# A change to a kernel

A Trainium2 kernel in Tile. Each change is traced through the code before it is run; then its result is given, and at the end why.

## The inputs

From the reference program:

~~~python
D_MODEL = 1024
BATCH = 1
SEQ = 256
DEPTH = 2
GRID_W = 64
CTX_LEN = 256
HEAD_DIM = 64
N_SLOTS = D_MODEL // HEAD_DIM
CONV_CH = D_MODEL // 2
CONV_W = 3
NA_HEADS = N_SLOTS // 2
NA_ROWS = 8
NA_COLS = 16
SWA_HEADS = N_SLOTS // 2
SWA_KV_HEADS = max(1, SWA_HEADS // 4)
SWA_WINDOW = 128
BLOCK = 128
DIFF_HEADS = N_SLOTS // 4
D_FF = 256 * math.ceil(8 * D_MODEL / 3 / 256)
N_EXPERTS = 8
TOP_K = 2
D_FF_EXPERT = D_FF // 2
ROPE_THETA = 10000.0
EPS = 1e-6
NEG = -1e30
N_EVEN = (DEPTH + 1) // 2
N_ODD = DEPTH // 2
NA_W = NA_HEADS * HEAD_DIM
EV_Q = 3 * CONV_CH + NA_W
EV_KV = 2 * NA_W
EV_OUT = CONV_CH + NA_W
C_Q = SWA_HEADS * HEAD_DIM
C_KV = SWA_KV_HEADS * HEAD_DIM
D_QK = DIFF_HEADS * 2 * HEAD_DIM
D_V = DIFF_HEADS * 2 * HEAD_DIM
OD_Q = C_Q + D_QK
OD_KV = 2 * C_KV + D_QK + D_V
OD_OUT = C_Q + D_V
NORM_EPS = 1e-6
D_FF_2 = 2816
CONV_CH_2 = 1024
CONV_WIDTH = 31
SSM_D_INNER = 1024
SSM_HEAD_DIM = 64
SSM_HEADS = SSM_D_INNER // SSM_HEAD_DIM
SSM_GROUPS = 2
def setup_inputs(seed=0):
    out = dict(first_inputs(seed))
    for name, value in second_inputs(seed + 1).items():
        if name != "x":
            out[name + "_2"] = value
    return out
def setup_inputs(seed=0):
    import zlib
    import numpy as np
    out = dict(_drawn_inputs(seed))
    spreads = {}
    factors = {'ev_q_g': 8.0,
     'ev_k_g': 8.0,
     'ev_rpb': 8.0,
     'od_cq_g': 8.0,
     'od_ck_g': 8.0,
     'od_sink': 8.0,
     'od_dq_g': 6.592,
     'od_dk_g': 3.808,
     'od_lam_q1': 2.892,
     'od_lam_k2': 4.086,
     'od_subln_g': 3.364,
     'conv_dw_b_2': 2.708,
     'conv_ln_b_2': 5.211,
     'ssm_conv_b_2': 3.173}
    for name, (base, spread) in spreads.items():
        noise = np.random.default_rng([zlib.crc32(name.encode()), seed]).standard_normal(out[name].shape)
        drawn = base * np.exp(spread * noise) if base else spread * noise
        out[name] = jnp.asarray(drawn.astype(out[name].dtype))
    for name, factor in factors.items():
        out[name] = (out[name] * factor).astype(out[name].dtype)
    return out
~~~

## The kernel

This version passes the check below. Parts that the changes do not touch are left out, as marked.

~~~python
import math
from collections import deque
from contextlib import ExitStack, nullcontext
import numpy as np
import concourse.bass as bass
import concourse.tile as tile
from concourse import mybir
from concourse._compat import with_exitstack
F32 = mybir.dt.float32
F32R = mybir.dt.float32r
I32 = mybir.dt.int32
AF = mybir.ActivationFunctionType
OP = mybir.AluOpType
AX = mybir.AxisListType
D = 1024
# ... lines 16 to 18 left out
C_ID, C_TRI, C_AFTER, C_BEFORE, C_IOTA, C_COL, C_TIE = 0, 128, 256, 384, 512, 640, 704
C_N = 768
# ... lines 21 to 27 left out
def shape_constants():
    p = np.arange(128)
    cm = np.zeros((128, C_N), np.float32)
# ... lines 31 to 37 left out
    c0 = np.clip(cq - 8, 0, 48)[:, None]
# ... lines 39 to 43 left out
    pos = np.stack([t // 64, t % 64], -1).astype(np.float32)
# ... lines 45 to 64 left out
class Side:
    def __init__(self, rate):
        self.rate, self.credit, self.tasks, self.posts = rate, 0.0, deque(), deque()
    def post(self, n, f):
        self.posts.append([n, f])
    def step(self):
# ... lines 71 to 81 left out
    def tick(self):
        self.credit += self.rate
        while self.credit >= 1.0:
            self.credit -= 1.0
            if not self.step():
                self.credit = 0.0
    def until(self, done):
        while not done() and self.step():
            pass
    def drain(self):
        while self.step():
            pass
class Prep:
    def __init__(self, net, src, scale, bias=None, name="x", late=False):
        self.net, self.src, self.scale, self.bias, self.name, self.late = net, src, scale, bias, name, late
        self.xs, self.done, self.o, self.rs = {}, set(), None, {}
# ... lines 98 to 100 left out
    def a(self, tt):
        if tt in self.xs or self.late:
            return
        n = self.net
        rs = self.norm(tt)
        x = n.t4([128, 1024], "xs")
        n.nc.vector.tensor_scalar(x, self.src(tt), rs, None, op0=OP.mult)
        self.xs[tt] = x
    def b(self, tt):
        if tt in self.done:
            return
        self.a(tt)
        self.done.add(tt)
        n = self.net
        if self.o is None:
            self.o = n.opnd(self.name)
        ts = slice(tt * 128, (tt + 1) * 128)
        x = self.src(tt) if self.late else self.xs.pop(tt)
# ... lines 119 to 121 left out
    def at(self, k, tt):
        ts = slice(tt * 128, (tt + 1) * 128)
        return self.o[0][:, k, ts], self.o[1][:, k, ts]
class Net:
    def __init__(self, ctx, tc, ins, out, stop=None):
        self.tc, self.nc, self.I, self.out, self.stop = tc, tc.nc, ins, out, stop
        E = ctx.enter_context
        self.cp = E(tc.tile_pool(name="cst", bufs=1))
        self.wr_p = E(tc.tile_pool(name="wr", bufs=3))
        self.wh_p = E(tc.tile_pool(name="wh", bufs=3))
        self.wl_p = E(tc.tile_pool(name="wl", bufs=3))
        self.a8_p = E(tc.tile_pool(name="a8", bufs=12))
        self.t4_p = E(tc.tile_pool(name="t4", bufs=4))
        self.t2_p = E(tc.tile_pool(name="t2", bufs=8))
        self.s_p = E(tc.tile_pool(name="small", bufs=20))
        self.ps_p = E(tc.tile_pool(name="ps", bufs=8, space=bass.MemoryType.PSUM))
# ... lines 138 to 143 stand in the diff
        for e in self.later:
            e[0] -= 1
        while self.later and self.later[0][0] <= 0:
            self.later.popleft()[1]()
        for s in self.sides:
            s.tick()
    def flush(self):
        while self.later:
            self.later.popleft()[1]()
    def a8(self, shape, dt, name):
        return self.a8_p.tile(shape, dt, name=name, tag="a8")
    def t4(self, shape, name, dt=F32):
        return self.t4_p.tile(shape, dt, name=name, tag="t4")
    def t2(self, shape, name, dt=F32):
        return self.t2_p.tile(shape, dt, name=name, tag="t2")
    def sm(self, n, name, dt=F32):
        tag, bufs = ("s8", 20) if n <= 8 else ("s32", 8)
        return self.s_p.tile([128, n], dt, name=name, tag=tag, bufs=bufs)
    def ps(self, shape, name):
        return self.ps_p.tile(shape, F32, name=name, tag="ps")
    def mm(self, out, lhsT, rhs, start=True, stop=True):
        self.nc.tensor.matmul(out, lhsT, rhs, start=start, stop=stop)
    def tr(self, out, in_):
        self.nc.tensor.transpose(out, in_, self.ident)
    def mm3(self, out, a, b, start, stop):
        self.mm(out, a[0], b[0], start, False)
        self.mm(out, a[0], b[1], False, False)
        self.mm(out, a[1], b[0], False, stop)
    def mm3s(self, out, a, b):
        ps = ((a[0], b[0]), (a[0], b[1]), (a[1], b[0]))
        return [lambda i=i, x=x, y=y: self.mm(out, x, y, i == 0, i == 2) for i, (x, y) in enumerate(ps)]
    def copy(self, out, in_, scale=1.0):
        self.nc.scalar.activation(out, in_, AF.Copy, scale=scale)
    def split(self, h, l, src):
        self.nc.scalar.activation(h, src, AF.Copy)
        self.split_op = self.nc.vector.tensor_sub(l, src, h.bitcast(F32))
    def split_scaled(self, h, l, src, scale):
        self.nc.scalar.activation(h, src, AF.Copy, scale=scale)
        self.split_op = self.nc.vector.scalar_tensor_tensor(l, src, scale, h.bitcast(F32), op0=OP.mult, op1=OP.subtract)
    def pin(self, **n):
        for kind, k in n.items():
            got = self.pinned[kind][:k]
            while len(got) < k:
# ... lines 187 to 192 stand in the diff
            return self.pinned[kind][i - 3][:, 0:shape[1] * shape[2]].rearrange("p (k c) -> p k c", k=shape[1])
        pool = {"r": self.wr_p, "h": self.wh_p, "l": self.wl_p}[kind]
        return pool.tile(shape, dt, name="w" + kind, tag="w")
    def unit(self, parts, kt, big=False):
        cols = sum(n for _, n in parts)
        raw = self.a8([128, kt, cols], F32, "wbr") if big else self.wtile("r", [128, kt, cols], F32)
        o = 0
        for ap, n in parts:
# ... lines 201 to 210 stand in the diff
                self.split(h[:, ks], l[:, ks], raw[:, ks])
        return h, l
    def wunit(self, parts, kt):
        return self.halves(self.unit(parts, kt))
    def wunits(self, parts, nk=8, step=4):
        return [self.wunit(parts(k * 128, min(k + step, nk) * 128), min(step, nk - k)) for k in range(0, nk, step)]
    def rsqrt(self, ss, n, scale, ss0=None):
        v = self.nc.vector
        x = self.sm(n, "rx")
        if ss0 is None:
            v.tensor_scalar(x, ss, scale, EPS, op0=OP.mult, op1=OP.add)
        else:
            x0 = self.sm(1, "rx0")
            v.tensor_scalar(x0, ss0, scale, EPS, op0=OP.mult, op1=OP.add)
            v.tensor_scalar(x, ss, scale, x0, op0=OP.mult, op1=OP.add)
        i = self.sm(n, "ri", I32)
        v.tensor_scalar(i, x.bitcast(I32), 1, None, op0=OP.logical_shift_right)
        y = self.sm(n, "ry")
# ... lines 229 to 231 left out
        else:
            x2 = self.sm(1, "rx2")
            v.tensor_scalar(x2, x, -0.5, None, op0=OP.mult)
            x = x2
        t = self.sm(n, "rt")
        for _ in range(3):
# ... lines 238 to 244 left out
    def sumsq(self, src, ss=None):
        ss = self.sm(1, "ssq") if ss is None else ss
        scr = self.t2([128, 512], "scr")
        self.nc.scalar.activation(scr[:, :src.free_size()], src, AF.Square, accum_out=ss)
        return ss
    def rms(self, halves, scale=1.0 / D):
        a, b = [self.sumsq(x) for x in halves]
        return self.rsqrt(b, 1, scale, a)
    def consts(self):
        nc, I = self.nc, self.I
        self.cm = self.cp.tile([128, C_N], F32, name="cm")
        nc.sync.dma_start(self.cm[:, 0:128], I["k_cm"][:, 0:128])
        self.ident = self.cm[:, C_ID:C_ID + 128]
# ... lines 258 to 272 left out
        nc, I = self.nc, self.I
        o = 0
        for name, sel, n in rows:
# ... lines 276 to 298 left out
    def v(self, name, sel, k, n=1):
# ... lines 300 to 305 left out
        for k0 in range(0, nk, per):
            kn = min(per, nk - k0)
            p = self.ps([128, kn, nt], "tp")
# ... lines 309 to 329 left out
    def block(self, out, lhs, tt, us, cs=slice(None), ks=None, first=True, last=True):
        step = us[0][0].shape[1]
# ... lines 332 to 337 left out
    def swiglu(self, lhs, nff, w1, w2, ntt, done, enter=None, lead=1, tail=2, pre=None, rs=None):
# ... lines 339 to 341 left out
        acc, hid, hh, w2u, pairs = {}, {}, {}, {}, {}
        def units(i):
            c0, n = chunks[i]
            return self.wunits(lambda r0, r1: w1(r0, r1, c0, n))
        def first(i, tt, us):
            n = chunks[i][1]
            p = self.ps([128, 2 * n], "gu")
            self.block(p, lhs, tt, us)
            g = self.t2([128, n], "sg")
            if rs is None:
                nc.scalar.activation(g, p[:, 0:n], AF.Silu)
                nc.vector.tensor_mul(g, g, p[:, n:2 * n])
            else:
                nc.scalar.activation(g, p[:, 0:n], AF.Silu, scale=rs[tt])
                nc.vector.scalar_tensor_tensor(g, p[:, n:2 * n], rs[tt], g, op0=OP.mult, op1=OP.mult)
            hid[i, tt] = g
        def turn(i):
            kt = chunks[i][1] // 128
            tp = self.ps([128, kt, ntt * 128], "ht")
            for tt in range(ntt):
                g = hid.pop((i, tt))
                for k in range(kt):
                    self.tr(tp[:, k, tt * 128:(tt + 1) * 128], g[:, k * 128:(k + 1) * 128])
            if ntt == 2:
                if i // 2 not in pairs:
                    pairs[i // 2] = self.a8([128, 2, 2, 2, 256], F32R, "hid")
                h, l = (pairs[i // 2][:, i % 2, j, 0:kt] for j in range(2))
            else:
                h, l = (self.t2([128, kt, 128], "hh", F32R) for j in range(2))
            self.split(h, l, tp)
            hh[i] = (h, l)
        def second(i, tt):
            c0, n = chunks[i]
            kt = n // 128
            if i not in w2u:
                w2u[i] = self.wunit([(w2[c0:c0 + n, :], 1024)], kt)
            h, l = hh[i]
            ts = slice(tt * 128, (tt + 1) * 128)
            for half in range(2):
                if i == 0:
                    acc[tt, half] = self.ps([128, 512], "acc")
                cs = slice(half * 512, half * 512 + 512)
                for k in range(kt):
                    self.mm3(acc[tt, half], (h[:, k, ts], l[:, k, ts]), (w2u[i][0][:, k, cs], w2u[i][1][:, k, cs]),
                             c0 + k == 0, c0 // 128 + k == nkt - 1)
                if c0 + n == nff:
                    done(tt, half, acc[tt, half])
            self.tick()
# ... lines 390 to 393 left out
        for tt in range(ntt):
# ... lines 395 to 413 left out
        for tt in range(1, ntt):
            for i in range(max(0, n_ - tail), n_):
                second(i, tt)
    def silu_c(self):
        nc, I = self.nc, self.I
# ... lines 419 to 423 left out
        self.sc = self.cp.tile([128, 8, 2], F32, name="sc")
# ... lines 425 to 428 left out
    def ada_raw(self, c, big=True):
        raw = []
# ... lines 431 to 436 left out
    def ada_rows(self, raw, between=lambda: None, hold=None):
# ... lines 438 to 533 left out
        ss = self.sm(nh * len(ps), "hss")
# ... lines 535 to 538 left out
        rs = self.rsqrt(ss, nh * len(ps), 1.0 / 64)
# ... lines 540 to 544 left out
    def layer0(self):
        nc, I = self.nc, self.I
        V = nc.vector
# ... lines 548 to 550 left out
        raw = {0: self.ada_raw(0, False)}
        xs = []
        for tt in range(4):
# ... lines 554 to 560 left out
        raw[2] = self.ada_raw(2)
        ur = [self.unit(parts(0)(0, 512), 4)]
        rows = [self.rows_in(VEC_ROWS[0], vr[:, 0])]
        raw[1] = self.ada_raw(1)
        raw[3] = self.ada_raw(3)
# ... lines 566 to 568 left out
        xT = [self.a8([128, 4, 512], F32, "xT%d" % i) for i in range(2)]
# ... lines 570 to 600 left out
        r0 = self.ada_rows(raw[0])
        for tt in range(2):
# ... lines 603 to 617 left out
        acc = self.a8([128, 2, 512], F32, "adacc")
# ... lines 619 to 621 left out
        def first(tt):
            p0[tt] = self.ps([128, 384], "pj")
            self.block(p0[tt], lhs, tt, us, last=False)
        first(0)
        first(1)
        for tt in range(4):
# ... lines 628 to 651 left out
                u.S = net.ps([128, 512], "S")
# ... lines 653 to 671 left out
                u.S = net.ps([128, 2, 256], "S")
# ... lines 673 to 719 left out
                def turn():
                    tp = net.ps([128, 4, 128], "ynt")
                    for qt in range(4):
                        net.tr(tp[:, qt], y[:, 2 * qt:2 * qt + 2, :])
                    net.split(yT[1][0][:, f], yT[1][1][:, f], tp.rearrange("p a b -> p (a b)"))
# ... lines 725 to 743 left out
                def turn(g=g, t0=t0, ns=ns):
                    tp = self.ps([128, 2, 256], "qkt")
                    for i, n in enumerate(ns):
                        for j in range(2):
                            self.tr(tp[:, j, i * 128:(i + 1) * 128], n[:, 2 * j:2 * j + 2, :])
                    ts = slice(t0 * 128, t0 * 128 + 256)
                    self.split_scaled(g.q[0][:, ts], g.q[1][:, ts], tp[:, 0], qg)
                    self.split_scaled(g.k[0][:, ts], g.k[1][:, ts], tp[:, 1], kg)
                    if t0:
                        att.tasks.append(g.run())
                        if g.f == 0:
                            ada.tasks.append(self.ada_cols(0, 2, 3, (0, 1), "g1", True))
                            ada.tasks.append(self.ada_cols(0, 3, 5, (0, 1)))
# ... lines 757 to 783 left out
        att.drain()
# ... lines 785 to 792 left out
        nc.vector.tensor_scalar(self.ones_r, self.ident, 0.0, 1.0, op0=OP.mult, op1=OP.add)
# ... lines 794 to 800 left out
        for half in range(2):
# ... lines 802 to 817 left out
        ada.drain()
# ... lines 819 to 827 left out
        nc, I = self.nc, self.I
        V = nc.vector
        w1, w3, w2 = I["ffn_w1"][0], I["ffn_w3"][0], I["ffn_w2"][0]
        acc = [self.a8([128, 2, 1024], F32, "facc%d" % s) for s in range(2)]
# ... lines 832 to 837 left out
        hid, g2 = {}, []
# ... lines 839 to 885 left out
                    p = self.ps([128, 512], "o0")
# ... lines 887 to 921 left out
        nc, I = self.nc, self.I
        V = nc.vector
# ... lines 924 to 932 left out
        sink, lam, two, sg = keep[:, 0:8], keep[:, 8:9], keep[:, 9:11], keep[:, 11:12]
# ... lines 934 to 940 left out
        V.tensor_scalar(lam, lam, LAM_INIT, None, op0=OP.add)
# ... lines 942 to 955 left out
    def layer1(self, nxt):
        nc, I = self.nc, self.I
        V = nc.vector
        net = self
        self.sides = []
        od, rt, sink, lam, sg = self.tab1
# ... lines 962 to 964 left out
        def rope(n, i, ni, tt, perm=False):
# ... lines 966 to 982 left out
        big = self.a8([128, 2048], F32, "swa")
# ... lines 984 to 990 left out
        for t0 in (0, 2):
# ... lines 992 to 1003 left out
            def turn(ns=ns, t0=t0):
                tp = self.ps([128, 2, 128], "ckt")
                for i in range(2):
                    self.tr(tp[:, i], ns[i])
                self.copy(ck[:, t0 * 128:t0 * 128 + 256], tp.rearrange("p a b -> p (a b)"),
                          self.v("od_ck_g", "h", 0) if t0 else 1.0)
            self.defer(4, turn)
        us = self.wunits(lambda r0, r1: [(w[r0:r1, 0:512], 512)])
        for tt in range(2):
# ... lines 1013 to 1016 left out
            def turn(n=n, tt=tt):
                tp = self.ps([128, 4, 128], "cqt")
                for f in range(4):
                    self.tr(tp[:, f], n[:, 2 * f:2 * f + 2, :])
                self.copy(cq[:, :, tt * 128:(tt + 1) * 128], tp)
                att.tasks.append(swa_run(tt))
# ... lines 1023 to 1029 left out
                u.S = net.ps([128, 512], "S")
# ... lines 1031 to 1049 left out
        def swa_run(qt):
# ... lines 1051 to 1061 left out
            def turn():
                tp = self.ps([128, 4, 128], "yct")
                for f in range(4):
                    self.tr(tp[:, f], y[:, 2 * f:2 * f + 2])
                self.split(yT[0][:, 0:4, qs], yT[1][:, 0:4, qs], tp)
                self.ready.add(("swa", qt))
# ... lines 1068 to 1077 left out
                    s = net.ps([128, 512], "S")
# ... lines 1079 to 1094 left out
        class Group:
# ... lines 1096 to 1104 left out
            def run(g):
# ... lines 1106 to 1109 left out
                ss = net.sm(2, "yss")
# ... lines 1111 to 1114 left out
                def turn():
                    tp = net.ps([128, 256], "ydt")
                    for qt in range(2):
                        net.tr(tp[:, qt * 128:(qt + 1) * 128], y[:, qt])
                    net.split_scaled(yT[0][:, 4 + h], yT[1][:, 4 + h], tp, sg)
                    net.ready.add(("diff", h))
                att.post(3, turn)
                yield
        for h in range(4):
            g = Group(h)
            us = self.wunits(lambda r0, r1: [(w[r0:r1, c + h * 128:c + h * 128 + 128], 128) for c in (512, 1280, 1792)])
            for t0 in (2, 0):
# ... lines 1127 to 1139 left out
                def turn(g=g, t0=t0, ns=ns, nh=nh):
                    tp = self.ps([128, nh // 2, 256], "dqt")
                    for i, n in enumerate(ns):
                        for j in range(nh // 2):
                            self.tr(tp[:, j, i * 128:(i + 1) * 128], n[:, 2 * j:2 * j + 2, :])
                    if t0:
                        self.copy(g.k[:, 256:512], tp[:, 0], self.v("od_dk_g", "h", 0))
                    else:
                        self.copy(g.q, tp[:, 0])
                        self.copy(g.k[:, 0:256], tp[:, 1])
                        att.tasks.append(g.run())
# ... lines 1151 to 1153 left out
        mo = self.moe_start()
        att.rate = 1.5
        ada.drain()
        def gates():
# ... lines 1158 to 1160 left out
        us, ps = {}, {}
# ... lines 1162 to 1167 left out
        for r in range(2):
            for half in range(2):
                raw = self.unit([(wo[r * 512:r * 512 + 512, half * 512:half * 512 + 512], 512)], 4)
# ... lines 1171 to 1180 left out
        att.drain()
        self.flush()
        self.sides = []
        for tt in range(2):
            for half in range(2):
                cs = slice(half * 512, half * 512 + 512)
                self.block(ps[tt, half], lambda k, t: tuple(o[:, k, t * 128:(t + 1) * 128] for o in yT), tt, us[half],
                           ks=[(1, 3)], first=False)
                y = self.t2([128, 512], "yg")
                V.tensor_mul(y, ps[tt, half], mo["g1"][:, cs])
                last = V.tensor_add(self.h[:, tt, cs], self.h[:, tt, cs], y)
        if self.stop != "h1m":
            with self.tc.issue_after(last.ins):
                mo["norm"](0)
            mo["norm"](1)
            mo["choose"]()
        if self.stop == "h1m":
            return
        self.moe(mo, nxt if self.stop != "h1f" else None)
    def moe_start(self):
        nc = self.nc
        V = nc.vector
        mo = {}
        rw = self.cp.tile([128, 8, 8], F32, name="rw")
        nc.scalar.dma_start(rw, self.I["moe_router"][0].rearrange("(k p) e -> p k e", p=128))
        sc, sh = self.ms(1, 0, 1)
        def shift():
            t = self.t4([128, 8, 128], "shb")
            for k in range(8):
                self.copy(t[:, k], self.ones, sh(k))
            p = self.ps([128, 8], "rb")
            for k in range(8):
                self.mm(p, t[:, k], rw[:, k], k == 0, k == 7)
            mo["rb"] = self.cp.tile([128, 8], F32, name="rb")
            self.nc.vector.tensor_copy(mo["rb"], p)
        def norm(tt):
            if "xh" not in mo:
                mo["xh"] = self.a8([128, 2, 1024], F32R, "mxh")
# ... lines 1219 to 1255 stand in the diff
                                    lg[:, i, :, None].to_broadcast([128, 8, 8]), op=op)
            V.tensor_mul(eq.rearrange("p i a b -> p i (a b)"), eq.rearrange("p i a b -> p i (a b)"),
# ... lines 1258 to 1267 stand in the diff
        nc, I, tc = self.nc, self.I, self.tc
        V = nc.vector
        g2 = mo["g2"]
        sc, sh = self.ms(1, 0, 1)
        xh, xl = mo["xh"], mo["xl"]
        gates, mask, pos, lg, rank = (mo[n] for n in ("gates", "mask", "pos", "lg", "rank"))
        def weigh():
            s0 = self.sm(16, "s0").rearrange("p (i e) -> p i e", i=2)
            s1 = self.sm(16, "s1").rearrange("p (i e) -> p i e", i=2)
            V.tensor_scalar(s0, rank, 0.0, None, op0=OP.is_equal)
            V.tensor_scalar(s1, rank, 1.0, None, op0=OP.is_equal)
            vv = self.sm(8, "topv")
            scr = self.sm(8, "tscr")
            for i in range(2):
                V.tensor_tensor_reduce(scr, s0[:, i], lg[:, i], 1.0, 0.0, OP.mult, OP.add, vv[:, i:i + 1])
                V.tensor_tensor_reduce(scr, s1[:, i], lg[:, i], 1.0, 0.0, OP.mult, OP.add, vv[:, 2 + i:3 + i])
            V.tensor_sub(vv[:, 4:6], vv[:, 2:4], vv[:, 0:2])
            nc.scalar.activation(vv[:, 4:6], vv[:, 4:6], AF.Exp)
            V.tensor_scalar(vv[:, 6:8], vv[:, 4:6], 1.0, None, op0=OP.add)
            V.reciprocal(vv[:, 0:2], vv[:, 6:8])
            V.tensor_mul(vv[:, 2:4], vv[:, 4:6], vv[:, 0:2])
            for i in range(2):
                V.tensor_scalar(s0[:, i], s0[:, i], vv[:, i:i + 1], None, op0=OP.mult)
                V.scalar_tensor_tensor(gates[:, i], s1[:, i], vv[:, 2 + i:3 + i], s0[:, i], op0=OP.mult, op1=OP.add)
        before = self.cm[:, C_BEFORE:C_BEFORE + 128]
        p = self.ps([128, 3, 8], "pos")
        self.mm(p[:, 0], before, mask[:, 0])
        self.mm(p[:, 1], before, mask[:, 1], True, False)
# ... lines 1296 to 1344 stand in the diff
            P[pair] = (gT, ST, gs)
            for k in range(8):
                p = self.ps([128, 256], "mgp")
                n = 0
                for x in (xh, xl):
                    for i in range(2):
                        self.mm(p, x[:, i, k * 128:(k + 1) * 128], S[:, i], n == 0, n == 3)
                        n += 1
                a = self.t2([128, 256], "am")
                nc.scalar.activation(a, p, AF.Identity, scale=sc(k), bias=sh(k))
                self.split(gT[0][:, k], gT[1][:, k], a)
                yield
            for j in range(2):
                e = 2 * pair + j
                p = self.ps([128, 256], "stp")
                for i in range(2):
                    self.tr(p[:, i * 128:(i + 1) * 128], S[:, i, j * 128:(j + 1) * 128].bitcast(F32))
                self.copy(ST[:, j], p)
                pg = self.ps([128, 1], "gsp")
                for i in range(2):
# ... lines 1365 to 1370 stand in the diff
                n = 0
                for j in range(2):
                    for x in (oh, ol):
                        self.mm(p, ST[:, j, i * 128:(i + 1) * 128], x[:, j, half * 512:half * 512 + 512], n == 0, n == 3)
                        n += 1
                return p
            def put(i, half, p):
                cs = slice(half * 512, half * 512 + 512)
                y = self.t2([128, 512], "ymo")
                V.tensor_mul(y, p, g2[:, cs])
                V.tensor_add(self.h[:, i, cs], self.h[:, i, cs], y)
            if nxt is not None and pair == 3:
                ps = [product(i, half) for i in range(2) for half in range(2)]
                for half in range(2):
                    put(0, half, ps[half])
                nxt.b(0)
                with self.tc.issue_after(self.split_op.ins):
                    for half in range(2):
                        put(1, half, ps[2 + half])
                return
            for i in range(2):
# ... lines 1392 to 1425 stand in the diff
        V = self.nc.vector
        rs = self.rsqrt(ss[1], 1, 1.0 / D, ss[0])
        if half_scale != 1.0:
            V.tensor_scalar(rs, rs, half_scale, None, op0=OP.mult)
        for half in range(2):
            cs = slice(half * 512, half * 512 + 512)
            y = self.t2([128, 512], "py")
            V.scalar_tensor_tensor(y, ps[half], rs, g[:, cs], op0=OP.mult, op1=OP.mult)
            V.tensor_add(self.h[:, i, cs], self.h[:, i, cs], y)
            if out is not None:
                (self.nc.scalar if half else self.nc.sync).dma_start(out[i * 128:(i + 1) * 128, cs], self.h[:, i, cs])
    def gain_row(self, l, n):
        g = self.t4([128, 1024], "grow")
# ... lines 1439 to 1442 left out
    def finish(self, l, gn, scale, nxt):
        g = self.gain_row(l, gn)
        got, ss = {}, {}
        def done(tt, half, p):
            got[tt, half] = p
            ss[tt, half] = self.sumsq(p)
            if half:
                self.post_norm([got[tt, 0], got[tt, 1]], [ss[tt, 0], ss[tt, 1]], tt, g, scale,
                               self.out[0] if nxt is None else None)
                if nxt is not None:
                    nxt.a(tt)
        return done
    def half_ffn(self, l, j, x, nxt):
        w1, w2 = self.I["ffn_w1_2"][l, j], self.I["ffn_w2_2"][l, j]
        self.swiglu(x.at, 2816, lambda r0, r1, c0, n: [(w1[r0:r1, c0:c0 + n], n), (w1[r0:r1, 2816 + c0:2816 + c0 + n], n)],
                    w2, 2, self.finish(l, (1, 5)[j], 0.5, nxt), x.b, 2, 4, rs=x.rs)
    def ssm(self, x, nxt):
        nc, I = self.nc, self.I
        V = nc.vector
# ... lines 1462 to 1493 left out
        def taps_pe(f):
# ... lines 1495 to 1502 left out
            nxt = diags(0)
            yield
            for j0 in range(0, 31, 4):
                dh = nxt
                if j0 + 4 < 31:
                    nxt = diags(j0 + 4)
# ... lines 1509 to 1540 left out
        self.pin(h=1,l=1)
        us = [glu_units(0), glu_units(1)]
        gl = [[], []]
        for tt in range(2):
# ... lines 1545 to 1547 left out
        self.pin(h=0, l=0)
# ... lines 1549 to 1560 left out
        for tt in range(2):
# ... lines 1562 to 1564 left out
        for tt in range(2):
            V.scalar_tensor_tensor(dt3[:, tt], p[:, tt], x.rs[tt], pr[:, 0:16], op0=OP.mult, op1=OP.add)
        mxz = self.sm(32, "mxz")
        V.tensor_scalar(mxz, dt, 0.0, None, op0=OP.max)
# ... lines 1569 to 1572 left out
        V.tensor_scalar(s, ab, 2.0, None, op0=OP.add)
# ... lines 1574 to 1589 left out
        after = self.cm[:, C_AFTER:C_AFTER + 128]
# ... lines 1591 to 1596 left out
        xT = self.a8([128, 8, 256], F32, "xsT")
# ... lines 1598 to 1618 left out
        def state():
# ... lines 1620 to 1642 left out
            for g in range(2):
                sp = self.ps([128, 512], "stp")
# ... lines 1645 to 1664 left out
        class Quad:
# ... lines 1666 to 1686 left out
            def pv(u):
                c, g, hq = u.c, u.g, u.hq
                cs = slice(c * 128, c * 128 + 128)
# ... lines 1690 to 1734 left out
        ssd.drain()
        pconv.drain()
        for tt in range(2):
# ... lines 1738 to 1777 left out
        for half in range(2):
# ... lines 1779 to 1782 left out
        conv.drain()
        self.sides = []
        done = self.finish(0, 3, 1.0, nxt)
        self.pin(h=1,l=1)
        us = [self.wunits(lambda r0, r1: [(wo[r0:r1, half * 512:half * 512 + 512], 512)]) for half in range(2)]
        for tt in range(2):
            for half in range(2):
                self.block(po[tt, half], lambda k, t: tuple(o[:, k, t * 128:(t + 1) * 128] for o in ya), tt, us[half],
                           first=False)
                done(tt, half, po[tt, half])
    def dilated(self, x, nxt):
        nc, I = self.nc, self.I
        V = nc.vector
# ... lines 1796 to 1800 left out
        class Unit:
# ... lines 1802 to 1809 left out
                    s = net.ps([128, len(gs) * n], "S")
# ... lines 1811 to 1829 left out
            def pv(u):
                g, h, qt = u.g, u.h, u.qt
                nt = 3 * (qt + 1)
                for j in range(nt):
                    b, kt = j // (qt + 1), j % (qt + 1)
# ... lines 1835 to 1886 left out
        att.drain()
        self.sides = []
        done = self.finish(1, 3, 1.0, nxt)
        wo = I["attn_w_o_2"][0]
        us = [self.wunit([(wo[:, half * 512:half * 512 + 512], 512)], 4) for half in range(2)]
        for tt in range(2):
# ... lines 1893 to 1898 left out
    def run(self):
# ... lines 1900 to 1913 left out
        for name, f, nx in steps:
            n = None if nx is None or stop == name else self.prep_h(*nx)
            self.pin(r=1,h=2,l=2)
# ... lines 1917 to 1920 left out
_INS = ['x', 'c', 'ctx', 'c_ctx', 'ada_w', 'ada_b', 'norm1_g', 'norm2_g', 'ev_w_in', 'ev_conv_w', 'ev_q_g', 'ev_k_g',
        'ev_rpb', 'ev_w_out', 'ffn_w1', 'ffn_w3', 'ffn_w2', 'od_w_in', 'od_cq_g', 'od_ck_g', 'od_sink', 'od_dq_g',
        'od_dk_g', 'od_lam_q1', 'od_lam_k1', 'od_lam_q2', 'od_lam_k2', 'od_subln_g', 'od_w_out', 'moe_router',
        'moe_w1', 'moe_w3', 'moe_w2', 'norm_g_2', 'ffn_w1_2', 'ffn_w2_2', 'hyb_w_in_2', 'conv_dw_w_2', 'conv_dw_b_2',
        'conv_ln_g_2', 'conv_ln_b_2', 'ssm_conv_w_2', 'ssm_conv_b_2', 'ssm_dt_bias_2', 'ssm_a_log_2', 'ssm_d_2',
        'ssm_norm_g_2', 'hyb_w_out_2', 'attn_w_qkv_2', 'attn_w_o_2']
def build(inputs, stop=None):
    import concourse.bacc as bacc
    nc = bacc.Bacc("TRN2", target_bir_lowering=False, num_devices=1)
    arrays, args = {}, {}
# ... lines 1931 to 1938 stand in the diff
    out = nc.dram_tensor("out_0_dram", (1, 256, 1024), F32, kind="ExternalOutput").ap()
    with tile.TileContext(nc) as tc:
        with ExitStack() as ctx:
            Net(ctx, tc, args, out, stop).run()
    return nc, arrays
def kernel(**inputs):
    from concourse.bass_utils import run_bass_kernel_spmd
    nc, arrays = build(inputs)
    r = run_bass_kernel_spmd(nc, [arrays], core_ids=[0])
    return r.results[0]["out_0_dram"]
~~~

## The check

Each version is built for the chip and then run in the instruction-level simulator with its race detector on. The run must end, and the outputs must be finite and agree with the reference within bounds. A version can fail by a data race, a semaphore race, a deadlock, NaN or inf, wrong values, a read of memory that it has not written, or a refusal by the build. The simulator fills memory that was never written with NaN and refuses most reads of bytes that still belong to an earlier tile. Tile gives a tile its slot at its first write; tiles of one tag take their slots in the order in which the code first writes them, while other ready work may be reordered; a deadlock over slots is found when the kernel is built.

## Change 1, to the kernel above

~~~diff
--- before.py
+++ after.py
@@ -138,6 +138,7 @@
         self.sides, self.later, self.ready = [], deque(), set()
         self.guard = None
         self.pinned, self.count = {"r": [], "h": [], "l": []}, {"r": 0, "h": 0, "l": 0}
+        self.only = {}
     def defer(self, n, f):
         self.later.append([n, f])
     def tick(self):
@@ -187,6 +188,9 @@
                 got.append(self.a8([128, 2048], F32 if kind == "r" else F32R, "wx" + kind))
             self.pinned[kind] = got
     def wtile(self, kind, shape, dt):
+        if self.only.get(kind):
+            self.only[kind].append(self.only[kind].pop(0))
+            return self.only[kind][-1][:, 0:shape[1] * shape[2]].rearrange("p (k c) -> p k c", k=shape[1])
         i = self.count[kind] % (3 + len(self.pinned[kind]))
         self.count[kind] += 1
         if i >= 3:
@@ -201,10 +205,10 @@
             self.nc.sync.dma_start(raw[:, :, o:o + n], ap.rearrange("(k p) c -> p k c", p=128))
             o += n
         return raw
-    def halves(self, raw):
+    def halves(self, raw, width=1024):
         kt, cols = raw.shape[1:]
         h, l = [self.wtile(x, [128, kt, cols], F32R) for x in "hl"]
-        step = max(1, 1024 // cols)
+        step = max(1, width // cols)
         for k in range(0, kt, step):
             ks = slice(k, min(k + step, kt))
             with self.tc.issue_after(self.guard.ins) if self.guard else nullcontext():
@@ -1219,37 +1223,41 @@
                 mo["xl"] = self.a8([128, 2, 1024], F32R, "mxl")
                 mo["xT"] = self.a8([128, 8, 256], F32, "mxT")
                 mo["ss"] = self.sm(4, "mss").rearrange("p (a b) -> p a b", a=2)
+                mo["p"] = {}
                 route = self.cp.tile([128, 5, 2, 8], F32, name="route")
                 for i, name in enumerate(("gates", "mask", "pos", "lg", "rank")):
                     mo[name] = route[:, i]
             h, xT = self.h[:, tt], mo["xT"]
+            ps = []
             for k0 in range(0, 8, 4):
                 p = self.ps([128, 4, 128], "mtp")
                 for k in range(4):
                     self.tr(p[:, k], h[:, (k0 + k) * 128:(k0 + k + 1) * 128])
+                ps.append(p)
+            for half in range(2):
+                self.sumsq(h[:, half * 512:half * 512 + 512], mo["ss"][:, half, tt:tt + 1])
+            for k0, p in ((0, ps[0]), (4, ps[1])):
                 for k in range(4):
                     dst = xT[:, k0 + k, tt * 128:(tt + 1) * 128]
                     if k % 2:
                         V.tensor_scalar(dst, p[:, k], sc(k0 + k), None, op0=OP.mult)
                     else:
                         self.copy(dst, p[:, k], sc(k0 + k))
-            for half in range(2):
-                self.sumsq(h[:, half * 512:half * 512 + 512], mo["ss"][:, half, tt:tt + 1])
+                if tt and not k0:
+                    ss = mo["ss"]
+                    V.tensor_add(ss[:, 0], ss[:, 0], ss[:, 1])
+                    mo["rs"] = self.rsqrt(ss[:, 0], 2, 1.0 / D)
+        def logits(tt):
+            p = mo["p"][tt] = self.ps([128, 8], "rl")
+            for k in range(8):
+                self.mm(p, mo["xT"][:, k, tt * 128:(tt + 1) * 128], rw[:, k], k == 0, k == 7)
         def choose():
-            p = self.ps([8, 256], "rl")
-            for k in range(8):
-                self.mm(p, rw[:, k], mo["xT"][:, k], k == 0, k == 7)
-            ss = mo["ss"]
-            V.tensor_add(ss[:, 0], ss[:, 0], ss[:, 1])
-            rs = mo["rs"] = self.rsqrt(ss[:, 0], 2, 1.0 / D)
-            lr = self.t2([8, 256], "lr")
-            V.tensor_copy(lr, p)
-            p = self.ps([128, 2, 8], "rlt")
             for i in range(2):
-                nc.tensor.transpose(p[:, i], lr[:, i * 128:(i + 1) * 128], self.ident[0:8, 0:8])
+                logits(i)
+            p, rs = mo["p"], mo["rs"]
             lg, gt, eq = mo["lg"], self.t2([128, 2, 8, 8], "gt"), self.t2([128, 2, 8, 8], "eq")
             for i in range(2):
-                V.scalar_tensor_tensor(lg[:, i], p[:, i], rs[:, i:i + 1], mo["rb"], op0=OP.mult, op1=OP.add)
+                V.scalar_tensor_tensor(lg[:, i], p[i], rs[:, i:i + 1], mo["rb"], op0=OP.mult, op1=OP.add)
             for t, op in ((gt, OP.is_gt), (eq, OP.is_equal)):
                 for i in range(2):
                     V.tensor_tensor(t[:, i], lg[:, i, None, :].to_broadcast([128, 8, 8]),
@@ -1258,10 +1266,7 @@
                          self.cm[:, None, C_TIE:C_TIE + 64].to_broadcast([128, 2, 64]))
             V.tensor_add(gt, gt, eq)
             V.tensor_reduce(mo["rank"], gt, AX.X, OP.add)
-            op = V.tensor_scalar(mo["mask"], mo["rank"], 1.5, None, op0=OP.is_lt)
-            with self.tc.issue_after(op.ins):
-                for i in range(2):
-                    self.split_scaled(mo["xh"][:, i], mo["xl"][:, i], self.h[:, i], rs[:, i:i + 1])
+            mo["chosen"] = V.tensor_scalar(mo["mask"], mo["rank"], 1.5, None, op0=OP.is_lt)
         mo.update(norm=norm, choose=choose, rw=rw, shift=shift)
         return mo
     def moe(self, mo, nxt):
@@ -1296,49 +1301,71 @@
         self.mm(p[:, 1], self.ones, mask[:, 0], False, True)
         self.mm(p[:, 2], self.ones, mask[:, 0], True, False)
         self.mm(p[:, 2], self.ones, mask[:, 1], False, True)
+        def halve(i, after):
+            with tc.issue_after(after.ins):
+                self.split_scaled(xh[:, i], xl[:, i], self.h[:, i], mo["rs"][:, i:i + 1])
+        halve(0, mo["chosen"])
         V.tensor_copy(pos, p[:, 0:2])
         cnt = self.sm(1, "cnt")
         V.tensor_reduce(cnt, p[:, 2], AX.X, OP.max)
         cnti = self.cp.tile([128, 1], I32, name="cnti")
-        last = V.tensor_copy(cnti, cnt)
-        raws = [self.unit(self.moe_w1(0, u * 512, u * 512 + 512, 0, 256), 4, big=True) for u in range(2)]
+        V.tensor_copy(cnti, cnt)
         rv = nc.values_load(cnti[0:1, 0:1], min_val=0, max_val=256)
-        with tc.If(rv > 128):
+        seq = self.moe_seq()
+        raws = [self.moe_raw(key, True) for key in seq[:2]] + [self.moe_raw(key) for key in seq[2:5]]
+        first = self.moe_pick(0, 0, pos, mask)
+        halve(1, first[1])
+        with tc.If(rv > 128, preferred_fallthrough_block=False):
             weigh()
-            self.moe_pass(1, xh, xl, gates, mask, pos, sc, sh, g2)
-        self.pin(r=1,h=0,l=0)
-        def pre():
-            weigh()
-            return [self.halves(raw) for raw in raws]
-        self.moe_pass(0, xh, xl, gates, mask, pos, sc, sh, g2, pre, nxt)
+            self.only = {"r": [self.a8([128, 2048], F32, "ovr%d" % i) for i in range(2)]}
+            self.moe_pass(1, xh, xl, gates, mask, pos, sc, sh, g2, 3)
+            self.only = {}
+        self.pin(r=1, h=1, l=1)
+        self.moe_pass(0, xh, xl, gates, mask, pos, sc, sh, g2, 4, raws, first[0], weigh, nxt)
         self.pin(r=0, h=0, l=0)
-    def moe_w1(self, e, r0, r1, c0, n):
-        return [(self.I[w][0][e][r0:r1, c0:c0 + n], n) for w in ("moe_w1", "moe_w3")]
-    def moe_pass(self, sp, xh, xl, gates, mask, pos, sc, sh, g2, pre=None, nxt=None):
-        nc, I = self.nc, self.I
+    def moe_seq(self):
+        items = [(e, i) for e in range(8) for i in range(6)]
+        seq = []
+        for n in range(len(items) + 2):
+            if n < len(items):
+                seq += [items[n] + (u,) for u in range(2 if items[n][1] < 5 else 1)]
+            if n >= 2:
+                seq.append(items[n - 2] + (2,))
+        return seq
+    def moe_raw(self, key, big=False):
+        e, i, u = key
+        shape = [128, 2 if i < 5 else 1, 1024] if u == 2 else [128, 4, 512] if i < 5 else [128, 8, 256]
+        raw = self.a8(shape, F32, "wbr") if big else self.wtile("r", shape, F32)
+        src = self.I["k_w2"][e, i] if u == 2 else self.I["k_w13"][e, 2 * i + u]
+        self.nc.sync.dma_start(raw, src[:, 0:shape[1] * shape[2]].rearrange("p (k c) -> p k c", k=shape[1]))
+        return raw
+    def moe_pick(self, sp, pair, pos, mask):
+        V = self.nc.vector
+        S = self.t2([128, 2, 256], "S1h", F32R)
+        for i in range(2):
+            for j in range(2):
+                e = 2 * pair + j
+                pp = pos[:, i, e:e + 1]
+                if sp:
+                    pp2 = self.sm(1, "pp2")
+                    V.tensor_scalar(pp2, pp, -128.0, None, op0=OP.add)
+                    pp = pp2
+                op = V.tensor_scalar(S[:, i, j * 128:(j + 1) * 128], self.cm[:, C_IOTA:C_IOTA + 128], pp,
+                                     mask[:, i, e:e + 1], op0=OP.is_equal, op1=OP.mult)
+        return S, op
+    def moe_pass(self, sp, xh, xl, gates, mask, pos, sc, sh, g2, ahead, raws=(), S0=None, weigh=None, nxt=None):
+        nc = self.nc
         V = nc.vector
-        w2 = I["moe_w2"][0]
-        iota = self.cm[:, C_IOTA:C_IOTA + 128]
         side = Side(1.0)
         self.sides = [side]
-        P = {}
+        P, gathered = {}, set()
         if sp:
             gT0 = self.opnd("mg")
             o0 = [self.a8([128, 2, 1024], F32R, "mo%d" % i) for i in range(2)]
-        q = {}
-        def gather(pair):
-            S = self.t2([128, 2, 256], "S1h", F32R)
-            for i in range(2):
-                for j in range(2):
-                    e = 2 * pair + j
-                    pp = pos[:, i, e:e + 1]
-                    if sp:
-                        pp2 = self.sm(1, "pp2")
-                        V.tensor_scalar(pp2, pp, -128.0, None, op0=OP.add)
-                        pp = pp2
-                    q["sel"] = V.tensor_scalar(S[:, i, j * 128:(j + 1) * 128], iota, pp, mask[:, i, e:e + 1],
-                                               op0=OP.is_equal, op1=OP.mult)
-            yield
+        def gather(pair, S=None):
+            if S is None:
+                S = self.moe_pick(sp, pair, pos, mask)[0]
+                yield
             gT = gT0 if sp else self.opnd("mg")
             ST = self.t2([128, 2, 256], "ST", F32R)
             gs = self.sm(2, "gslot")
@@ -1365,6 +1392,7 @@
                     self.mm(pg, S[:, i, j * 128:(j + 1) * 128].bitcast(F32), gates[:, i, e:e + 1], i == 0, i == 1)
                 V.tensor_copy(gs[:, j:j + 1], pg)
                 yield
+            gathered.add(pair)
         def scatter(pair, ST, oh, ol):
             def product(i, half):
                 p = self.ps([128, 512], "msc")
@@ -1392,34 +1420,88 @@
                 for half in range(2):
                     put(i, half, product(i, half))
                     yield
-        g = gather(0)
+        seq, raws = deque(self.moe_seq()), deque(raws)
+        ready, acc, hid, hh, o = deque(), {}, {}, {}, {}
+        def split_next():
+            if seq:
+                key = seq.popleft()
+                ready.append(self.halves(raws.popleft() if raws else self.moe_raw(key), 2048))
+        def first(e, i):
+            pair, j = divmod(e, 2)
+            gT = P[pair][0]
+            n = 256 if i < 5 else 128
+            p = self.ps([128, 2 * n], "gu")
+            k = 0
+            while k < 8:
+                h, l = ready.popleft()
+                for q in range(h.shape[1]):
+                    self.mm3(p, [x[:, k, j * 128:(j + 1) * 128] for x in gT], (h[:, q], l[:, q]), k == 0, k == 7)
+                    k += 1
+                if k == 8:
+                    g = self.t2([128, n], "sg")
+                    nc.scalar.activation(g, p[:, 0:n], AF.Silu)
+                    V.tensor_mul(g, g, p[:, n:2 * n])
+                    hid[e, i] = g
+                split_next()
+                self.tick()
+        def turn(e, i):
+            g = hid.pop((e, i))
+            kt = 2 if i < 5 else 1
+            tp = self.ps([128, kt, 128], "ht")
+            for k in range(kt):
+                self.tr(tp[:, k], g[:, k * 128:(k + 1) * 128])
+            x = self.t2([128, 2, kt, 128], "hh", F32R)
+            self.split(x[:, 0], x[:, 1], tp)
+            hh[e, i] = x
+        def second(e, i):
+            pair, j = divmod(e, 2)
+            x = hh.pop((e, i))
+            h, l = ready.popleft()
+            for half in range(2):
+                if i == 0:
+                    acc[half] = self.ps([128, 512], "acc")
+                cs = slice(half * 512, half * 512 + 512)
+                for k in range(h.shape[1]):
+                    self.mm3(acc[half], (x[:, 0, k], x[:, 1, k]), (h[:, k, cs], l[:, k, cs]), i == 0 and k == 0, i == 5)
+                if i == 5:
+                    if j == 0 and half == 0:
+                        o[pair] = o0 if sp else [self.a8([128, 2, 1024], F32R, "mo%d" % q) for q in range(2)]
+                    gs = P[pair][2]
+                    self.split_scaled(o[pair][0][:, j, cs], o[pair][1][:, j, cs], acc.pop(half), gs[:, j:j + 1])
+            split_next()
+            self.tick()
+            if i == 5 and j == 1:
+                side.tasks.append(scatter(pair, P.pop(pair)[1], *o.pop(pair)))
+        g = gather(0, S0)
+        if S0 is None:
+            next(g)
+        split_next()
         next(g)
-        if pre:
-            with self.tc.issue_after(q["sel"].ins):
-                pre = pre()
-        for _ in range(8):
+        if weigh:
+            weigh()
+        for _ in range(3):
+            next(g)
+        split_next()
+        for _ in range(4):
             next(g)
         side.tasks.append(g)
-        for pair in range(4):
-            gT, ST, gs = P.pop(pair)
-            o = o0 if sp else []
-            for j in range(2):
-                e = 2 * pair + j
-                if j == 1 and pair < 3 and not sp:
-                    side.tasks.append(gather(pair + 1))
-                def done(tt, half, p):
-                    cs = slice(half * 512, half * 512 + 512)
-                    if not o:
-                        o.extend(self.a8([128, 2, 1024], F32R, "mo%d" % i) for i in range(2))
-                    self.split_scaled(o[0][:, j, cs], o[1][:, j, cs], p, gs[:, j:j + 1])
-                self.swiglu(lambda k, tt: tuple(o[:, k, j * 128:(j + 1) * 128] for o in gT), 1408,
-                            lambda r0, r1, c0, n: self.moe_w1(e, r0, r1, c0, n), w2[e], 1, done, pre=pre)
-                pre = None
-            side.drain()
-            side.tasks.append(scatter(pair, ST, *o))
-            if sp and pair < 3:
-                side.tasks.append(gather(pair + 1))
-                side.drain()
+        for _ in range(ahead - 2):
+            split_next()
+        items = [(e, i) for e in range(8) for i in range(6)]
+        for n in range(len(items) + 2):
+            if n < len(items):
+                e, i = items[n]
+                if i == 0 and e % 2 == 0 and e:
+                    if sp:
+                        side.tasks.append(gather(e // 2))
+                    side.until(lambda: e // 2 in gathered)
+                if i == 0 and e % 2 and e < 7 and not sp:
+                    side.tasks.append(gather(e // 2 + 1))
+                first(e, i)
+            if 0 < n <= len(items):
+                turn(*items[n - 1])
+            if n >= 2:
+                second(*items[n - 2])
         side.drain()
         self.sides = []
     def post_norm(self, ps, ss, i, g, half_scale, out=None):
@@ -1931,8 +2013,17 @@
     consts = dict(zip(("k_cm", "k_od", "k_dl"), shape_constants()))
     col = np.arange(64)
     rel = np.clip(col[None, :] - col[:, None] + 15, 0, 30)
+    w13 = np.stack([np.asarray(inputs[w])[0] for w in ("moe_w1", "moe_w3")], 2).reshape(8, 8, 128, 2, 1408)
+    k13 = np.zeros((8, 11, 128, 2048), np.float32)
+    w13, k13[:, 10] = w13.transpose(0, 2, 1, 3, 4), w13[..., 1280:].transpose(0, 2, 1, 3, 4).reshape(8, 128, 2048)
+    for i in range(10):
+        k13[:, i] = w13[:, :, i % 2 * 4:i % 2 * 4 + 4, :, i // 2 * 256:i // 2 * 256 + 256].reshape(8, 128, 2048)
+    consts["k_w13"] = k13
+    k2 = np.zeros((8, 12, 128, 1024), np.float32)
+    k2[:, 0:11] = np.asarray(inputs["moe_w2"])[0].reshape(8, 11, 128, 1024)
+    consts["k_w2"] = k2.reshape(8, 6, 2, 128, 1024).transpose(0, 1, 3, 2, 4).reshape(8, 6, 128, 2048)
     consts["k_rpb"] = np.asarray(inputs["ev_rpb"])[0][:, 4:11][:, :, rel].transpose(0, 2, 1, 3)
-    for name in [n for n in _INS if n != "ev_rpb"] + list(consts):
+    for name in [n for n in _INS if n not in ("ev_rpb", "moe_w1", "moe_w2", "moe_w3")] + list(consts):
         a = np.ascontiguousarray(inputs[name] if name in inputs else consts[name])
         arrays[f"in_{name}_dram"] = a
         args[name] = nc.dram_tensor(f"in_{name}_dram", a.shape, mybir.dt.from_np(a.dtype), kind="ExternalInput").ap()
~~~

### Trace

1. Hunks in order.
- `__init__`, `wtile`: `self.only`, a rotating list of fixed `a8` tiles that overrides the pool for one kind.
- `halves`: a `width` argument; the MoE passes 2048.
- `norm`: both PSUM `mtp` tiles are held, `sumsq` moves up, `rsqrt` moves into `tt=1`.
- `logits`/`choose`: per-tile PSUM `rl` [128,8], with `xT` as lhsT.
- The `xh`/`xl` split moves to `halve` in `moe`.
- `moe`: five prefetched raws, `moe_pick` and `halve` ahead of the `If`, `preferred_fallthrough_block=False`, two `ovr` tiles, `pin(r=1, h=1, l=1)`.
- `moe_seq`, `moe_raw`, `moe_pick`, and a flat pipeline in `moe_pass` (tags `w`, `a8`, `t2`, `ps`).
- `build`: `k_w13` [8,11,128,2048], `k_w2` [8,6,128,2048].

2. Is `rs` ready and right? In `norm(1)` at `k0=0`, all four `ss[:, half, tt]` are written: two in `norm(0)`, two just above. `ss[:,0]+=ss[:,1]` gives one sum per tile. `logits` yields tokens×experts from fp32 operands with K=128, M=128, N=8, which replaces the old transpose. `halve(0)` and `halve(1)` write `xh`/`xl` before any gather reads them. Closed.

3. Do the host layouts match? After the stack and reshape `w13` is (e,k,p,w,c). The tuple's right side is evaluated with the old `w13`, so `k13[:,10]` is (e,p,k,w,128), which is 8×256 per partition and matches [128,8,256]. For i<10 the slice is (e,p,4 k,w,256), matching [128,4,512] with w1 in 0:256 and w3 in 256:512. Index `2*i+u` gives chunk i, k half u; i=5 gives 10. `k2` becomes (e,i,p,k,1024); i=5 reads 0:1024, row block 10. `Silu(p[:,0:n])*p[:,n:2n]` fits both shapes.

4. Does `ready` pop in `seq` order? At each n, `seq` lists the first-units of item n, then the w2 unit of item n-2. The loop runs `first(n)`, `turn(n-1)`, `second(n-2)`: the same order. n=0 pops (0,0,0),(0,0,1); n=2 pops (0,2,0),(0,2,1),(0,0,2); n=49 pops (7,5,2). Each pop is followed by one `split_next`, so the queue stays at `ahead`. Accumulation starts at `i == 0 and k == 0` and stops at `i == 5`, where kt=1. `acc[half]` of expert e is popped at n=6e+7, and the next is made at 6e+8. The order holds.

5. Can the h/l ring be overwritten early in pass 0? With `h=1` the ring is three pool slots plus one pinned tile, and `ahead=4`. Unit m+4 is traced after unit m's matmuls, so the pinned tile is rewritten only after its reader, and four consecutive units hold exactly one pinned and three pool tiles. In pass 1, `ahead=3`, and three pool slots suffice for three units at any pin count. The `ovr` tiles alternate, and each raw is split straight after its load is traced.

6. Are the prefetched `seq[2:5]` raws safe? They take `wtile("r")` before `pin(r=1)`, and stay live across the `If`, whose body uses `only` and no `wr` slot. Three tiles in three slots fit. They are split as units 2, 3, 4, before or as later raws ask for those slots; unit 5's raw waits on unit 2's split, already traced. Had an earlier pin left r above 0, three consecutive indices would still be distinct. No cycle appears.

7. Does `a8` (12 slots) hold inside the `If`? Live: `h`, `xh`, `xl`, two big raws, two `ovr`, `gT0`, two `o0`. `opnd` is left out; its use as `o[0][:, k, ts]`, [128,8,256] fp32r of 8 KiB each, suggests two tiles, giving 11. `xT` is last read in `logits`, before the `If`. Where `g2` lives is not printed; if it is an `a8` tile the total is 12. The margin is one slot or none, against two or three before.

8. `a8` in pass 0. At the start: `h`, `xh`, `xl`, two raws, three pins, `gT` of pair 0 = 10. Steady state: pair p's `o` is made at n=12p+7 and scattered after n=12p+13. `gather(p+1)` is queued at n=12p+6, while `gT(p)` is read until n=12p+11. So from 12p+7 to 12p+11: 3 + 3 pins + 4 `gT` + 2 `o` = 12. The scatter of pair p-1, queued at 12p+1, needs about five ticks at three per trip, so it is finished by 12p+3. The old peak was the same with one pin, 10. For pair 3, `nxt.b(0)` takes an `opnd` when the `gT` tiles are done. The peak is 12, still within the pool.

9. PSUM (8 banks). Two `acc`, `gu`, `ht`, one side tile (`mgp`, `stp`, `gsp` or `msc`): about 5. The final scatter holds four `msc` after both `acc` are read. The `pos` tile is last read by the `cnt` reduce, before the `If`. `norm` holds two `mtp`; each has ScalarE and VectorE readers, as before, under Tile's bank tracking.

10. `t2` (8 slots of 2 KiB). `hh` is [128,2,2,128] fp32r, 2048 bytes, and `S`, `ST` are 2048 bytes, so the slot does not grow. Live in the loop: `sg` up to two, `hh` up to two, `ST` of pair p and p+1, `S`, one `am` or `ymo`: 8 at the worst. The short-lived `am` is released by its own split, and `hh(n-2)` waits only on weights and PE work traced independently of later `t2` tiles. In the `If`, the held `first[0]` adds one, but pass 1 gathers between pairs with `side.until`: at n=12, `S`, two `ST`, held `S0`, `sg(11)`, `hh(10)`, `am` make 7. After that `S` is gone and the scatter adds `ymo`.

11. Does pass 1 overwrite shared tiles early? `gather(e//2)` rewrites `gT0` at n=12p, after `first` of item 12p-1 was traced. `o0` is rewritten at n=12p+7, after the scatter queued at 12p+1 was traced. `P.pop(pair)` at 12p+13 follows the last use of `gT` and `gs`. Program order closes each.

12. Generator counts for pair 0: 1+3+4 `next` calls cover the eight k yields, and `P[0]` is set on the first of them. `weigh()` writes `gates` before the j loop reads them. `gs` shares tag `s8` (20 slots) for about 13 trips, in which pass 1 adds four `pp2` and one `gs`. `mo["rs"]` is now last read before the `If`. Closed.

13. Builder questions. `issue_after(first[1].ins)` puts the VectorE half of `halve(1)` behind an earlier-traced instruction, so no cycle forms. `preferred_fallthrough_block` is not confirmed by any printed line, and the Trainium skill does not say. Instructions now stand between `values_load` and `tc.If`; none rewrites `cnti`.

14. Weighing. No step leads to a certain fault. The possible ones, in order: a slot deadlock on `a8` found at build time, then a refusal of the `If` keyword. The riskiest new access is the rewrite of the pinned h/l tile, closed by `split_next()` standing after the `mm3` loop with `ahead=4` against a ring of 4. The version is expected to pass.

Verdict before the run: it passes the check (chance of passing: 70 in 100).

### Result

The version deadlocked.

~~~text
DeadlockException: Deadlock detected!
Tile wr_11845 (needed by I-11846, InstDMACopy from kernel.py::1340) is waiting for a slot of tag 'w' of pool 'wr' (bufs=3); all of that tag's slots are held by wr_8234, wr_8236, wr_8238.
Tile S1h_8273 (needed by I-8247, BassTileConditionalBlock from kernel.py::1318) is waiting for a slot of tag 't2' of pool 't2' (bufs=8); only 1 of that tag's slots is held (by S1h_8240), but this control-flow block can't start until as many are free as its body uses.
If the tiles on a line above must be live at the same time, raise bufs= for their tag or give some of them another tag.
  line 2037, in kernel: nc, arrays = build(inputs)
  line 2031, in build: with tile.TileContext(nc) as tc:
~~~

## Trying a fix

The block's line is the root: `BassTileConditionalBlock` needs as many free `t2` slots as its body uses, and `S1h_8240` already holds one of the eight. That tile is the `S` of `first = self.moe_pick(0, 0, pos, mask)`, written before the `If` and read only by pass 0's `gather(0, S0)` after it. Pass 1 makes far more than eight `t2` tiles, so its body rotates through all eight; step 10's count of seven live tiles does not meet this rule. The `wr` line follows: `wr_8234`, `wr_8236` and `wr_8238` are the `seq[2:5]` raws, whose splits also stand behind the block. A repair must keep the early selection outside `t2`. Tag `t4` has larger slots and no printed use in the body; picking after the `If` would undo the prefetch.

~~~diff
--- before.py
+++ after.py
@@ -1314,5 +1314,5 @@
         seq = self.moe_seq()
         raws = [self.moe_raw(key, True) for key in seq[:2]] + [self.moe_raw(key) for key in seq[2:5]]
-        first = self.moe_pick(0, 0, pos, mask)
+        first = self.moe_pick(0, 0, pos, mask, True)
         halve(1, first[1])
         with tc.If(rv > 128, preferred_fallthrough_block=False):
@@ -1340,7 +1340,7 @@
         self.nc.sync.dma_start(raw, src[:, 0:shape[1] * shape[2]].rearrange("p (k c) -> p k c", k=shape[1]))
         return raw
-    def moe_pick(self, sp, pair, pos, mask):
+    def moe_pick(self, sp, pair, pos, mask, early=False):
         V = self.nc.vector
-        S = self.t2([128, 2, 256], "S1h", F32R)
+        S = (self.t4 if early else self.t2)([128, 2, 256], "S1h", F32R)
         for i in range(2):
             for j in range(2):
~~~

No `t2` tile then crosses the `If`, so its body can have all eight slots; the 2 KiB selection fits a 4 KiB `t4` slot without enlarging the pool. It is released after `gather(0)`, before pair 3 may ask `t4` for `xs`. Left-out code may hold other `t4` tiles. The larger risk is `a8`: likely eleven tiles at the block and twelve in pass 0, against twelve slots, with the home of `g2` unprinted. A pass is more likely than not. Chance of passing: 72 in 100.

The patched version passed the check.

The pass confirms that one `t2` tile held across the `If` caused the deadlock, and that `t4` and `a8` have room; the patched version was not run on a chip. The patch cures the fault and adds no order; a `t4` slot is held across the block instead. "Would undo the prefetch" is too wide: a later pick gives up the early `S`, while the five raws stay. The `a8` forecast guessed at left-out lines.

## Why change 1 failed

The rule comes from the message: a control-flow block cannot start until each tag has as many free slots as the body takes of it, so a tile that is live across the block and not used in it takes one from its own tag. The message measures what the body uses, which need not be the peak of tiles live at one time in it.

Before the change, `S` was made inside `gather`, so pass 0 wrote its first selection after the block, and the raws held across the block were big `a8` tiles.

On a chip. The build stops while the instructions are being ordered, so no program exists and nothing reaches a chip.

The trace in hindsight. Step 10 reached the place and closed it wrongly: "In the `If`, the held `first[0]` adds one", then "make 7". That sum treats the body like straight-line code that takes slots one tile at a time.

The change hinted at the danger: it adds `self.only` so that the body avoids the held `wr` slots. The held `t2` slot had no such guard.

Step 6's "No cycle appears" looks at the raws alone, but their splits stand behind a block that cannot start.

Step 14 ranked a slot deadlock on `a8` first, then a refusal of the `If` keyword. The patched version passes with the `a8` tiles and `preferred_fallthrough_block=False` unchanged, so neither was a fault.

To carry over. When a change hoists a pool tile above a `tc.If` and its last reader stands in or after the block, check whether the body cycles tiles through the same tag. Compare the slots that are not held at entry by tiles the block does not use with the body's demand, which can be the whole pool, not with its peak of live tiles.
